# A change to a kernel

A Trainium2 kernel in raw Bass. Each change is traced through the code before it is run; then its result is given, and at the end why.

## The inputs

From the reference program:

~~~python
D_MODEL = 2048
BATCH = 1
SEQ = 256
DEPTH = 1
Q_BLOCK = 128
ROPE_THETA = 10000.0
NORM_EPS = 1e-6
MLA_HEADS = 8
MLA_NOPE_DIM = 128
MLA_ROPE_DIM = 64
MLA_V_DIM = 128
MLA_Q_LORA = 512
MLA_KV_LORA = 256
MLA_OUT = MLA_HEADS * MLA_V_DIM
DIFF_HEADS = 4
DIFF_HEAD_DIM = 128
DIFF_V_DIM = 2 * DIFF_HEAD_DIM
DIFF_W = DIFF_HEADS * 2 * DIFF_HEAD_DIM
DIFF_OUT = DIFF_HEADS * DIFF_V_DIM
MIX_WIDTH = MLA_OUT + DIFF_OUT
IN_SPLITS = (MLA_Q_LORA, MLA_KV_LORA, MLA_ROPE_DIM, DIFF_W, DIFF_W, DIFF_W)
IN_WIDTH = sum(IN_SPLITS)
MEM_TOKENS = 256
X_HEADS = 4
X_HEAD_DIM = 128
X_WIDTH = X_HEADS * X_HEAD_DIM
FFN_HIDDEN = int(math.ceil(8 * D_MODEL / 3 / 256) * 256)
PLE_DIM = 256
HEAD_DIM = 128
ATTN_HEADS = 8
RET_HEADS = 8
ATTN_WIDTH = ATTN_HEADS * HEAD_DIM
RET_WIDTH = RET_HEADS * HEAD_DIM
MIX_WIDTH_2 = ATTN_WIDTH + RET_WIDTH
IN_COLS = 3 * ATTN_WIDTH + 4 * RET_WIDTH
D_FF = -(-(8 * D_MODEL) // (3 * 256)) * 256
MOBA_BLOCK = 256
MOBA_TOPK = 3
MOBA_Q_CHUNK = 32
def setup_inputs(seed=0):
    out = dict(first_inputs(seed))
    for name, value in second_inputs(seed + 1).items():
        if name != "x":
            out[name + "_2"] = value
    return out
def setup_inputs(seed=0):
    import zlib
    import numpy as np
    out = dict(_drawn_inputs(seed))
    spreads = {}
    factors = {'g_q_lat': 8.0,
     'g_kv_lat': 8.0,
     'g_diff_sub': 3.783,
     'g_xattn': 8.0,
     'g_mem': 8.0,
     'g_ffn': 3.384,
     'q_norm_2': 8.0,
     'k_norm_2': 8.0,
     'g_ret_2': 2.997,
     'g_ple_2': 22.25,
     'b_ple_gate_2': 200.0}
    for name, (base, spread) in spreads.items():
        noise = np.random.default_rng([zlib.crc32(name.encode()), seed]).standard_normal(out[name].shape)
        drawn = base * np.exp(spread * noise) if base else spread * noise
        out[name] = __import__('jax').numpy.asarray(drawn.astype(out[name].dtype))
    for name, factor in factors.items():
        out[name] = (out[name] * factor).astype(out[name].dtype)
    return out
~~~

## The kernel

This version passes the check below. Parts that the changes do not touch are left out, as marked.

~~~python
from contextlib import ExitStack, contextmanager
import numpy as np
import concourse.bass as bass
from concourse import mybir
F32 = mybir.dt.float32
F32R = mybir.dt.float32r
I32 = mybir.dt.int32
ALU = mybir.AluOpType
ACT = mybir.ActivationFunctionType
AX = mybir.AxisListType
P = 128
T = 256
TT = T // P
# ... lines 14 to 17 left out
UK = 2
UE = UK * NB
RING = 4
MLA_H, NOPE, ROPE, Q_LAT, KV_LAT = 8, 128, 64, 512, 256
# ... lines 22 to 32 left out
BCOLS = CB * T
VECTORS = (("g_mix", KC), ("g_q_lat", Q_LAT // P), ("g_kv_lat", KV_LAT // P), ("g_xattn", KC), ("g_mem", KC),
# ... lines 35 to 40 left out
VN = sum(n for _, n in VECTORS)
# ... lines 42 to 49 left out
U_IN = (Q_LAT + 512 + 3 * 1024) // NB * (KC // UK)
U_UQ = 3 * (Q_LAT // P // UK)
U_UKV = 4 * (KV_LAT // P // UK)
U_X = KC // UK
U_RES = D // NB * (KC // UK)
U_XO = D // NB * (CB // UK)
U_MLP = 2 * sum(GROUPS) * (KC // UK) + sum(D // NB * g * CB // UK for g in GROUPS)
U_IN2 = 14 * (KC // UK)
U_PLE = D // NB * (PLE // P // UK)
# ... lines 59 to 67 left out
    def add(self, n=1):
        self.fixed += n
        return self.value()
# ... lines 71 to 92 left out
def nth(n, kinds):
    return sum(kind in kinds for kind, _ in JOBS[:n + 1])
# ... lines 95 to 99 left out
def two_blocks(nc: bass.Bass, stream, x_in, vectors, consts, tables, positions, out):
    with ExitStack() as ctx:
# ... lines 102 to 113 left out
        heads = sb("heads", [P, 14 * BCOLS])
        tmp_a = sb("tmp_a", [P, BCOLS])
# ... lines 116 to 123 left out
        r_aux = heads[:, 54 * T:55 * T + TT]
# ... lines 125 to 141 left out
        block_taken = sem("block_taken")
        rows_ready = sem("rows_ready")
        squares_ready = sem("squares_ready")
# ... lines 145 to 170 left out
        def chunks(t, first, n=CB):
            return t[:, first * T:(first + n) * T]
# ... lines 173 to 183 left out
        cos_n, sin_n = tab[:, 2 * T:3 * T], tab[:, 3 * T:4 * T]
        probs = (tmp_a, tmp_b, tmp_d)
        both_pt = pt[:, :, :].rearrange("p a b -> p (a b)")
        DQ, DK, DV, QN, QR, KN, MV, KR = 0, 8, 16, 24, 32, 36, 44, 52
# ... lines 188 to 190 left out
        NU = KC // UK
# ... lines 192 to 195 left out
        def _(sp):
# ... lines 197 to 219 left out
        def _(pool):
# ... lines 221 to 226 left out
        def _(pe):
            units, blocks, operands, seen, tiles, means, rotated, spreads = (Tally() for _ in range(8))
            job = [0]
            norm, mix = (norm_hi, norm_lo), (mix_hi, mix_lo)
# ... lines 231 to 234 left out
            def one_block(n_units, act, k0=0, token_major=False, need=None, mid=None, mid_at=5):
                mids = mid if isinstance(mid, dict) else {mid_at: mid} if mid else {}
                act_hi, act_lo = act
                blocks.add()
                slot = (blocks.fixed - 1) % 2
                if blocks.fixed > 2:
                    pe.wait_ge(block_taken, blocks.value(2))
                for ki in range(n_units):
                    units.add()
                    s = (units.fixed - 1) % RING
                    pe.wait_ge(raw_read, unit_split())
                    if need:
                        pe.wait_ge(*need(ki))
                    for c in range(TT if token_major else CB):
                        for kk in range(UK):
                            k = k0 + ki * UK + kk
                            clear = ki == 0 and kk == 0 and (token_major or c % 2 == 0)
                            if token_major:
                                order = ((w_hi, act_hi), (w_lo, act_hi), (w_hi, act_lo))
                            else:
                                order = ((w_hi, act_hi), (w_hi, act_lo), (w_lo, act_hi))
                            for i, (w, a) in enumerate(order):
                                if token_major:
                                    last = pe.matmul(acc[:, slot, c * NB:(c + 1) * NB],
                                                     a[:, k * T + c * P:k * T + (c + 1) * P],
                                                     w[:, s, kk * NB:(kk + 1) * NB], start=clear and i == 0,
                                                     stop=ki == n_units - 1, skip_group_check=True)
                                else:
                                    last = pe.matmul(acc[:, slot, c * T:(c + 1) * T],
                                                     w[:, s, kk * NB + c * P:kk * NB + (c + 1) * P],
                                                     a[:, k * T:(k + 1) * T], start=clear and i == 0,
                                                     stop=ki == n_units - 1, skip_group_check=True)
                    last.then_inc(w_used, 1)
                    if ki in mids:
                        mids[ki]()
# ... lines 270 to 327 left out
            def operand_need(base):
                return lambda ki: (operand_ready, base + ki * UK // CB + 1)
            def residual(n_units, act, need=None, mid=None, peel=False):
                if mid or peel:
                    one_block(n_units, act, need=need, mid=mid)
                    one_block(n_units, act)
                with turns(pe, NBD // 2 - bool(mid or peel), {units: 2 * n_units, blocks: 2}):
                    for _ in range(2):
                        one_block(n_units, act, need=None if mid or peel else need)
            def mlp(need):
                for g, n in enumerate(GROUPS):
                    if g == 0:
                        one_block(NU, norm, need=need, mid=added_sums())
                        one_block(NU, norm)
                    with turns(pe, n - (g == 0), {units: 2 * NU, blocks: 2}):
                        one_block(NU, norm)
                        one_block(NU, norm)
                    down = operand_need(operands.fixed)
                    operands.add(n)
                    nd = n * CB // UK
                    with turns(pe, NBD // 2, {units: 2 * nd, blocks: 2}):
                        for _ in range(2):
                            one_block(nd, mix, need=down)
            def scores(n):
# ... lines 352 to 366 left out
                for comp in range(2 if kind == "diff" else 1):
                    parts = {"diff": [(DQ + 2 * h + comp, DK + 2 * h + comp)],
                             "mla": [(QN + h, KN + h), (QR + h // 2, KR + h % 2)],
                             "cross": [(XQ + h, XK + h)], "moba": [(AQ + h, AK + h)]}[kind]
                    for t in range(TT):
                        width = (t + 1) * P if kind == "moba" else T
                        for i, (q, k) in enumerate(parts):
                            at = (comp * TT + t) * T
                            last = pe.matmul(acc[:, slot, at:at + width],
                                             heads[:, q * T + t * P:q * T + (t + 1) * P],
                                             heads[:, k * T:k * T + width], start=t == 0 and i == 0,
                                             stop=i == len(parts) - 1, skip_group_check=True)
                last.then_inc(scores_done, 1)
            def transposes(n):
                kind, h = JOBS[n]
                if kind == "ret":
                    return
                pe.wait_ge(probs_ready, nth(n, SOFT))
                if n >= 2 and nth(n - 2, SOFT):
                    pe.wait_ge(probsT_ready, nth(n - 2, SOFT))
                means_read()
                prob = probs[n % 3]
                for kk in range(TT):
                    for t in range(kk if kind == "moba" else 0, TT):
                        last = pe.transpose(pt[:, n % 2, kk * T + t * P:kk * T + (t + 1) * P],
                                            prob[:, t * T + kk * P:t * T + (kk + 1) * P], ident)
                last.then_inc(trans_done, 1)
                transposed[0] = n
            def values(n):
                kind, h = JOBS[n]
                if kind == "ret":
                    pe.wait_ge(decayed_ready, nth(n, ("ret",)))
                else:
                    pe.wait_ge(probsT_ready, nth(n, SOFT))
                released(n - 2)
                means_read()
                prob_t = tmp_c[:, n % 2 * 2 * T:(n % 2 + 1) * 2 * T]
                first, width, wide = {"diff": (DV, 8 * P, 2), "mla": (MV, 8 * P, 1), "cross": (XV, 4 * P, 1),
                                      "ret": (RV, 8 * P, 1), "moba": (AV, 8 * P, 1)}[kind]
                for e in range(wide):
                    for kk in range(TT):
                        q0 = kk * P if kind in ("ret", "moba") else 0
                        v = first * T + kk * width + (h * wide + e) * P
                        last = pe.matmul(po[:, n % 2, e * T + q0:(e + 1) * T], heads[:, v:v + P],
                                         prob_t[:, kk * T + q0:(kk + 1) * T], start=kk == 0 and e == 0,
                                         stop=kk == TT - 1, skip_group_check=True)
                last.then_inc(head_done, 1)
                job[0] = n + 1
            def first_scores():
                assert slot_of(job[0]) == blocks.fixed % 2
                pe.wait_ge(block_taken, blocks.fixed - 1)
                pe.wait_ge(heads_ready, rotated.fixed)
                scores(job[0])
            def attend(n_jobs, at=None, after=None, started=False):
                n0 = job[0]
                pe.wait_ge(block_taken, blocks.fixed)
                for i in range(n_jobs + 3):
                    if started <= i < n_jobs:
                        scores(n0 + i)
                    if at and i in at:
                        at[i]()
                    if 2 <= i < n_jobs + 2:
                        transposes(n0 + i - 2)
                    for n in outputs_at(n0, n_jobs, i):
                        values(n)
                    if after and i in after:
                        after[i]()
            pe.wait_ge(lam_ready, 1)
            pe.matmul(po[:, 1, 0:2], ones[:, :], lam[:, 0:2], start=True, stop=True).then_inc(sums_done, 1)
            one_block(NU, norm, need=operand_need(0), mid=added_sums(True))
            one_block(NU, norm, mid=tile_sums(Q_LAT // P))
            one_block(NU, norm, mid=tile_sums(KV_LAT // P, True))
            one_block(NU, norm)
# ... lines 440 to 449 stand in the diff
            attend(len(FIRST_JOBS), {7: lambda: head_sums(chunks(heads, DK, 8), 2), 9: spread}, started=True)
            one_block(NU, norm, need=lambda ki: (raw_read, AT_MEM + ki * UK // CB + 1),
                      mid=added_sums(True, chunks(heads, DV)))
            one_block(NU, norm, token_major=True)
            operands.add(1)
            pe.wait_ge(operand_ready, operands.fixed)
            pe.wait_ge(head_split, MLA_H)
            residual(NU, mix)
            one_block(NU, norm, need=operand_need(operands.fixed), mid=added_sums())
            operands.add(NBD)
            attend(len(CROSS_JOBS))
            residual(CB // UK, mix, need=lambda ki: (head_split, MLA_H + UK * (ki + 1)))
            need = operand_need(operands.fixed)
            operands.add(NBD)
            mlp(need)
            def both_sums():
                token_sums(tmp_c, CB, (sums_ready, seen.add(2 * NBD)), both=True)
                token_sums(tmp_b, CB, bank=1, both=True)
            one_block(NU, norm, need=operand_need(operands.fixed), mid=both_sums, mid_at=3)
            operands.add(NBD)
            for b in range(1, 5):
                one_block(NU, norm, token_major=b == 4, mid={1: lambda: head_sums(tmp_b), 3: spread})
            one_block(NU, norm, token_major=True)
            with turns(pe, 2, {units: 2 * NU, blocks: 2}):
                one_block(NU, norm)
                one_block(NU, norm)
            rotated.add(ROTATED_SECOND)
            one_block(NU, norm)
            one_block(NU, norm)
            one_block(NU, norm, token_major=True)
            one_block(NU, norm, token_major=True, mid=first_scores)
            def embedding():
                pe.wait_ge(exp_ready, nth(len(JOBS), SOFT))
                one_block(1, norm, need=lambda ki: (raw_read, AT_P + N_MEM + N_DECAY + N_P))
            last_step = len(SECOND_JOBS) + 2
            attend(len(SECOND_JOBS), {5: lambda: head_sums(chunks(heads, RK)), 7: spread,
                                      9: lambda: head_sums(chunks(heads, RK + 4)), 11: spread},
                   {last_step - 2: embedding, last_step - 1: embedding, last_step: embedding}, started=True)
            embedding()
            operands.add(2)
            pe.wait_ge(operand_ready, operands.fixed)
            pe.wait_ge(head_split, nth(len(JOBS), SPLIT))
            residual(NU, mix, peel=True)
            need = operand_need(operands.fixed)
            operands.add(NBD)
            mlp(need)
            residual(NU, norm, need=operand_need(operands.fixed), mid=added_sums())
            assert units.fixed == UNITS
        @block.scalar
        def _(act):
            raws, units, taken, rows, means, nmaxs = (Tally() for _ in range(6))
            job = [0]
            def take_raw():
                raws.add()
                at = raws.fixed - 1
                turn = at // RING + 1
                if raws.turn is not None:
                    turn = raws.turn * (raws.per // RING) + turn
                act.wait_ge(raw_landed[at % RING], turn * 16)
                return raw[:, at % RING, :]
            def split(n):
                for _ in range(n):
                    if units.turn is None and units.fixed == UNITS:
                        return
                    src = take_raw()
                    units.add()
                    if units.fixed > RING:
                        act.wait_ge(w_used, units.value(RING))
                    act.activation(w_hi[:, (units.fixed - 1) % RING, :], src, ACT.Copy).then_inc(w_hi_ready, 1)
# ... lines 519 to 525 left out
            def wait_taken(n=1):
                act.wait_ge(block_taken, taken.add(n))
# ... lines 528 to 534 left out
            def squares(src, dst=tmp_a[:, :]):
                act.activation(dst, src, ACT.Square).then_inc(squares_ready, 1)
            def swap(half):
                for a in range(0, P, 2 * half):
                    act.activation(tmp_b[a:a + half, :], tmp_a[a + half:a + 2 * half, :], ACT.Copy)
                    last = act.activation(tmp_b[a + half:a + 2 * half, :], tmp_a[a:a + half, :], ACT.Copy)
# ... lines 541 to 545 left out
            def residual(n_units, name, peel=0):
# ... lines 547 to 549 left out
                with turns(act, (NBD - peel) // 2, {units: 2 * n_units, raws: 2 * n_units, taken: 2}) as i:
# ... lines 551 to 553 left out
            def mlp(last_gain):
                def pair(i, first=False):
# ... lines 556 to 560 left out
                    act.activation(tmp_b[:, :], tmp_a[:, :], ACT.Sigmoid).then_inc(func_ready, 1)
                    split(NU)
                    taken.add()
                    wait_rows()
                    act.activation(block_of(mix_hi, i), tmp_b[:, :], ACT.Copy).then_inc(hi_ready, 1)
                for g, n in enumerate(GROUPS):
                    nd = n * CB // UK
# ... lines 568 to 570 left out
                    with turns(act, n - first, {units: 2 * NU, raws: 2 * NU, taken: 2, rows: 1}) as i:
                        pair(i + first)
                    if g < len(GROUPS) - 1:
                        with turns(act, NBD // 2, {units: 2 * nd, raws: 2 * nd, taken: 2}):
                            split(2 * nd)
                            taken.add(2)
# ... lines 577 to 618 left out
                act.wait_ge(head_done, n + 1)
                if kind == "diff":
                    act.activation(chunks(heads, DQ + 2 * h, 2), po[:, n % 2, :], ACT.Copy).then_inc(kept_ready, 1)
                elif kind == "ret":
                    act.activation(chunks(heads, RQ + h, 1), po[:, n % 2, 0:T], ACT.Copy).then_inc(kept_ready, 1)
                else:
                    act.activation(chunks(mix_hi, h, 1), po[:, n % 2, 0:T], ACT.Copy).then_inc(hi_ready, 1)
            def attend(n_jobs, at=None, started=False):
                n0 = job[0]
                for i in range(n_jobs + 3):
                    if 2 <= i < n_jobs + 2:
                        copy_transposed(n0 + i - 2)
                    if started <= i < n_jobs:
                        exps(n0 + i)
                    for n in outputs_at(n0, n_jobs, i):
                        keep(n)
                    if at and i in at:
                        at[i]()
                job[0] += n_jobs
            def head_squares(src, dst, kept):
                act.wait_ge(kept_ready, kept)
                act.activation(dst, src, ACT.Square).then_inc(tile_squares, 1)
            def wait_scaled():
                act.wait_ge(ms_ready, means.add())
            def head_hi(first, src, wait=wait_scaled):
                wait()
                act.activation(chunks(mix_hi, first, src.shape[1] // T), src, ACT.Copy).then_inc(kept_hi_ready, 1)
            act.wait_ge(vec_landed, 16)
            def start_hi(b):
                act.wait_ge(x_landed[b], 16)
                hi_gained(block_of(x, b), norm_hi, b, "g_mix")
            def start_squares(b):
                if b:
                    act.wait_ge(sums_ready, b)
                squares(block_of(x, b))
            for b in range(2):
                start_hi(b)
                split(2)
            for b in range(NBD):
                if b < 2:
                    start_hi(b + 2)
                start_squares(b)
                split(1)
            wait_rows()
            act.activation(lam[:, 2:4], lam[:, 2:4], ACT.Exp).then_inc(func_ready, 1)
            split(2)
            roots(r_main[:, :])
            split(2)
            wait_taken()
            act.activation(tmp_c[:, :], tmp_a[:, :], ACT.Square).then_inc(tile_squares, 1)
            hi_gained(tmp_a, mix_hi, 0, "g_q_lat")
            split(4)
            wait_rows()
            act.activation(tab[:, :], tab[:, :], ACT.Sin).then_inc(func_ready, 1)
            split(2)
            roots(r_aux[:, 0:T])
            split(2)
            wait_taken()
            act.activation(tmp_c[:, 0:2 * T], tmp_a[:, 0:2 * T], ACT.Square).then_inc(tile_squares, 1)
            for c in range(KV_LAT // P):
                last = act.activation(chunks(mix_hi, CB + c, 1), chunks(tmp_a, c, 1), ACT.Copy,
                                      scale=gain("g_kv_lat", c))
            last.then_inc(hi_ready, 1)
            split_with_root(r_kv[:, :])
            wait_taken()
            swap(P // 2)
            for _ in range(3):
# ... lines 686 to 698 stand in the diff
            def memory(m):
                src = take_raw()
                if m == 0:
                    wait_rows()
                else:
                    act.wait_ge(sums_ready, NBD + m)
                squares(src, chunks(heads, DV + CB))
                hi_gained(src, norm_hi, m, "g_mem")
            attend(len(FIRST_JOBS), {
                6: lambda: head_squares(chunks(heads, DQ, 8), chunks(heads, DK, 8), DIFF_H),
                7: lambda: roots(r_head[:, :]),
                10: lambda: head_hi(8, chunks(heads, DQ, 8)),
                11: lambda: memory(0), 12: lambda: memory(1), 13: lambda: memory(2), 14: lambda: memory(3)},
                   started=True)
            split_with_root(r_aux[:, :])
            taken.add(2)
            split(NU)
            residual(NU, "g_xattn")
            split_with_root(r_main[:, 0:T])
            taken.add()
            attend(len(CROSS_JOBS))
            residual(CB // UK, "g_ffn")
            mlp(None)
            split(4)
            roots(r_aux[:, :])
            split(2)
            means.add()
            wait_rows()
            act.activation(r_main[:, :], r_main[:, :], ACT.Sqrt).then_inc(root_ready, 1)
            split(2)
            for b in range(4):
                wait_taken()
                act.activation(tmp_b[:, :], tmp_a[:, :], ACT.Square).then_inc(tile_squares, 1)
                split(2)
                roots(r_head[:, :])
                split(2)
                wait_scaled()
                swap(P // 2)
                split(4)
            taken.add(2)
            split(NU)
            with turns(act, 4, {units: NU, raws: NU, taken: 1}):
                split(NU)
                wait_taken()
                swap(P // 2)
            for b in range(2):
                split(NU)
                wait_taken()
                act.activation(tmp_b[:, :], tmp_a[:, :], ACT.Sigmoid).then_inc(func_ready, 1)
            split(2 * NU)
            taken.add(2 + NBD)
            def embedding():
                src = take_raw()
                act.activation(norm_hi[:, 0:2 * T], src[:, 0:2 * T], ACT.Copy).then_inc(hi_ready, 1)
            raws.add(N_DECAY)
            ret_kept = DIFF_H + 4
            attend(len(SECOND_JOBS), {
                4: lambda: head_squares(chunks(heads, RQ), chunks(heads, RK), ret_kept),
                5: lambda: roots(r_head[:, :]),
                8: lambda: (means.add(), head_hi(8, chunks(heads, RQ), wait_rows),
                            head_squares(chunks(heads, RQ + 4), chunks(heads, RK + 4), ret_kept + 4)),
                9: lambda: roots(r_head[:, :]),
                12: lambda: (means.add(), head_hi(12, chunks(heads, RQ + 4), wait_rows)),
                13: embedding, 17: lambda: split(1), 18: lambda: split(1)}, started=True)
            split(2)
            residual(NU, "g_ffn_2")
            mlp("g_ple_2")
            for b in range(NBD):
# ... lines 767 to 771 left out
                for c in range(CB):
                    last = act.activation(chunks(tmp_b, c, 1), chunks(tmp_a, c, 1), ACT.Sigmoid,
# ... lines 774 to 777 left out
        def _(dve):
            (raws, units, ends, taken, his, squared, added, sums, roots_n, swaps, funcs, rows, own,
             kept_his, means) = (Tally() for _ in range(15))
# ... lines 781 to 787 left out
            def split(n):
                for _ in range(n):
                    if units.turn is None and units.fixed == UNITS:
                        return
                    src = next_raw()
                    dve.wait_ge(w_hi_ready, units.add())
                    s = (units.fixed - 1) % RING
                    dve.tensor_tensor(w_lo[:, s, :], src, w_hi[:, s, :].bitcast(F32), ALU.subtract)\
                        .then_inc(raw_read, 1)
            def block_end(n_units):
                dve.wait_ge(w_used, ends.add(n_units))
                taken.add()
                return acc[:, (taken.fixed - 1) % 2, :]
            def took(ins):
                ins.then_inc(block_taken, 1)
                dve.wait_ge(block_taken, taken.value())
            def take_scaled(n_units, dst, r):
                src = block_end(n_units)
                took(dve.tensor_tensor(by_chunk(dst), by_chunk(src), over_chunks(r[:, 0:T]), ALU.mult))
# ... lines 807 to 843 left out
            def add_squares(src=tmp_a, dst=tmp_c):
# ... lines 845 to 861 left out
            def rotate(dst, cos, sin):
                dve.wait_ge(swap_ready, swaps.add())
                dve.tensor_tensor(by_chunk(dst), by_chunk(tmp_a[:, :]), over_chunks(cos), ALU.mult)
                link(dve.tensor_tensor(by_chunk(tmp_b[:, :]), by_chunk(tmp_b[:, :]), over_chunks(sin), ALU.mult))
                dve.tensor_tensor(dst, dst, tmp_b[:, :], ALU.add).then_inc(heads_ready, 1)
# ... lines 867 to 873 left out
            def residual(n_units, name):
                clear_sums(tmp_c)
                with turns(dve, NBD // 2, {units: 2 * n_units, raws: 2 * n_units, ends: 2 * n_units, taken: 2,
# ... lines 877 to 880 left out
            def mlp(last_gain):
                def pair(i, first=False):
# ... lines 883 to 886 left out
                    take_scaled(NU, tmp_a[:, :], r_main)
                    split(NU)
                    dve.wait_ge(func_ready, funcs.add())
                    link(dve.tensor_tensor(tmp_a[:, :], tmp_a[:, :], tmp_b[:, :], ALU.mult))
                    take_scaled(NU, tmp_b[:, :], r_main)
                    dve.tensor_tensor(tmp_b[:, :], tmp_b[:, :], tmp_a[:, :], ALU.mult).then_inc(rows_ready, 1)
                    dve.wait_ge(rows_ready, rows.add())
                    low(block_of(mix_lo, i), tmp_b[:, :], block_of(mix_hi, i))
                for g, n in enumerate(GROUPS):
                    nd = n * CB // UK
# ... lines 897 to 899 left out
                    with turns(dve, n - first, {units: 2 * NU, raws: 2 * NU, ends: 2 * NU, taken: 2, funcs: 1,
                                                own: 1, rows: 1, his: 1}) as i:
                        pair(i + first)
                    if g < len(GROUPS) - 1:
                        with turns(dve, NBD // 2, {units: 2 * nd, raws: 2 * nd, ends: 2 * nd, taken: 2}) as i:
# ... lines 905 to 909 left out
                    else:
                        clear_sums(tmp_c, tmp_b)
                        with turns(dve, NBD // 2, {units: 2 * nd, raws: 2 * nd, ends: 2 * nd, taken: 2, squared: 4,
# ... lines 913 to 1024 left out
            dve.tensor_tensor(vec[:, VCOL["g_both"]:VCOL["g_both"] + KC], vec[:, VCOL["g_final"]:VCOL["g_final"] + KC],
                              vec[:, VCOL["g_mix_2"]:VCOL["g_mix_2"] + KC], ALU.mult)
            for b in range(2):
                low_gained(block_of(x, b), (norm_hi, norm_lo), b, "g_mix")
                split(2)
            for b in range(NBD):
                if b < 2:
                    low_gained(block_of(x, b + 2), (norm_hi, norm_lo), b + 2, "g_mix")
                add_squares()
                split(1)
            dve.wait_ge(sums_done, sums.add())
            dve.tensor_copy(lam[:, 2:4], po[:, 1, 0:2]).then_inc(rows_ready, 1)
            dve.wait_ge(rows_ready, rows.add())
            dve.wait_ge(con_landed, 32)
            pos, angle, turn_n = heads[:, 0:T], heads[:, BCOLS:2 * BCOLS], heads[:, 2 * BCOLS:3 * BCOLS]
            link(dve.tensor_copy(pos, tmp_b[:, 0:T].bitcast(I32)))
            for i in range(4):
                last = dve.tensor_scalar(chunks(angle, i, 1), pos, con[:, C_FREQ + i // 2:C_FREQ + i // 2 + 1], None,
                                         ALU.mult)
            link(last)
            dve.wait_ge(func_ready, funcs.add())
            link(dve.tensor_tensor(lam[:, 0:1], lam[:, 3:4], lam[:, 2:3], ALU.subtract))
            link(dve.tensor_scalar(lam[:, 0:1], lam[:, 0:1], -LAMBDA_INIT, None, ALU.add))
            split(2)
            token_norm(r_main, D, True)
            split(2)
            take_scaled(NU, tmp_a[:, :], r_main)
            low_gained(tmp_a, (mix_hi, mix_lo), 0, "g_q_lat")
            for i in range(4):
                last = dve.tensor_scalar(chunks(turn_n, i, 1), chunks(angle, i, 1), 1.0 / (2 * np.pi),
                                         0.25 if i % 2 == 0 else 0.0, ALU.mult, ALU.add)
            link(last)
            link(dve.tensor_scalar(turn_n, turn_n, ROUNDER, None, ALU.add))
            split(1)
            link(dve.tensor_scalar(turn_n, turn_n, -ROUNDER, None, ALU.add))
            for part in TWO_PI_PARTS:
                split(1)
                link(dve.scalar_tensor_tensor(out=angle, in0=turn_n, scalar=-part, in1=angle, op0=ALU.mult,
                                              op1=ALU.add))
            for i in (0, 2):
                last = dve.tensor_scalar(chunks(angle, i, 1), chunks(angle, i, 1), float(np.pi / 2), None, ALU.add)
            link(last)
            dve.tensor_scalar(tab[:, :], angle, PI_IN, -PI_IN, ALU.min, ALU.max).then_inc(rows_ready, 1)
            rows.add()
            split(2)
            token_norm(r_aux, Q_LAT)
            split(2)
            dve.wait_ge(func_ready, funcs.add())
            for i, s in enumerate((sin_w, sin_n)):
                last = dve.tensor_scalar(s, s, con[:, C_FREQ + 2 + i:C_FREQ + 3 + i], None, ALU.mult)
            link(last)
            take_scaled(NU, tmp_a[:, :], r_main)
            low_gained(tmp_a, (mix_hi, mix_lo), 0, "g_kv_lat", n=KV_LAT // P, first=CB)
            link(dve.tensor_tensor(chunks(tmp_a, 2, 2), chunks(tmp_a, 2, 2), chunks(tab, 2, 2), ALU.mult))
            for half in range(2):
                rows_ = slice(half * P // 2, (half + 1) * P // 2)
                last = dve.tensor_tensor(chunks(heads, KR + half, 1)[rows_, :], chunks(tmp_a, 2, 1)[rows_, :],
                                         chunks(tmp_a, 3, 1)[rows_, :], ALU.add)
            last.then_inc(heads_ready, 1)
            split_with_norm(r_kv, KV_LAT, True)
            take_scaled(NU, tmp_a[:, :], r_main)
            rotate(chunks(heads, DQ), cos_w, sin_w)
            for b in range(1, 4):
                split(NU)
                take_scaled(NU, tmp_a[:, :], r_main)
                rotate(chunks(heads, DQ + b * CB), cos_w, sin_w)
# ... lines 1091 to 1105 stand in the diff
            maxima(0)
            split(2)
            normalise(0)
            split(2)
            take_token_major(NU, DV, 8 * P, 1, r_main)
            mem_sums, mem_squares = chunks(heads, DV), chunks(heads, DV + CB)
            def clear_memory_sums():
                dve.memset(mem_sums, 0.0).then_inc(rows_ready, 1)
                dve.wait_ge(rows_ready, rows.add())
            def memory(m):
                src = next_raw()
                add_squares(mem_squares, mem_sums)
                low_gained(src, (norm_hi, norm_lo), m, "g_mem", done=raw_read)
            attend(len(FIRST_JOBS), {
                7: lambda: head_mean_squares(2 * P, EPS_DIFF),
                8: lambda: head_inverses(1.0 - LAMBDA_INIT),
                9: diff_scale,
                11: lambda: (kept_low(8, chunks(heads, DQ, 8)), clear_memory_sums()),
                12: lambda: memory(0), 13: lambda: memory(1), 14: lambda: memory(2), 15: lambda: memory(3)}, started=True)
            split_with_norm(r_aux, D, True)
            take_scaled(NU, chunks(heads, XK), r_aux)
            split(NU)
            take_token_major(NU, XV, 4 * P, 0, r_aux)
            residual(NU, "g_xattn")
            split_with_norm(r_main, D)
            take_scaled(NU, chunks(heads, XQ), r_main)
            attend(len(CROSS_JOBS))
            residual(CB // UK, "g_ffn")
            mlp(None)
            split(4)
            token_norm(r_aux, D, True)
            dve.wait_ge(sums_done, sums.add())
            dve.tensor_scalar(r_main[:, :], po[:, 1, 0:T + TT], 1.0 / D, None, ALU.mult).then_inc(ms_ready, 1)
            means.add()
            link(dve.tensor_tensor(r_kv[:, :], r_aux[:, :], r_aux[:, :], ALU.mult))
            link(dve.tensor_tensor(r_main[:, :], r_main[:, :], r_kv[:, :], ALU.mult))
            dve.tensor_scalar(r_main[:, :], r_main[:, :], EPS, None, ALU.add).then_inc(rows_ready, 1)
            dve.wait_ge(rows_ready, rows.add())
            split(2)
            root_ready_of(r_main[:, :])
            link(dve.tensor_tensor(r_main[:, :], r_main[:, :], r_aux[:, :], ALU.mult))
            split(2)
            take_scaled(NU, tmp_a[:, :], r_main)
            dve.wait_ge(tab_landed, 16)
            for b in range(4):
                split(2)
                head_mean_squares(P, EPS)
                split(1)
                head_inverses()
                split(1)
                dve.wait_ge(sums_done, sums.add())
                scaled(dve.scalar_tensor_tensor(out=tmp_a[:, :], in0=tmp_a[:, :],
                                                scalar=gain("q_norm_2" if b < 2 else "k_norm_2", 0), in1=both_pt,
                                                op0=ALU.mult, op1=ALU.mult))
                split(2)
                rotate(chunks(heads, AQ + b * CB), cos_w, sin_w)
                split(2)
                if b < 3:
                    take_scaled(NU, tmp_a[:, :], r_main)
            for b in range(2):
                take_token_major(NU, AV, 8 * P, b, r_main)
                for c in range(KC // 2 * b, KC // 2 * (b + 1)):
                    xs = chunks(x, c, 1)
                    dve.scalar_tensor_tensor(out=xs, in0=xs, scalar=gain("g_final", c), in1=r_aux[:, 0:T],
                                             op0=ALU.mult, op1=ALU.mult)
                if b == 0:
                    split(NU)
            with turns(dve, 2, {units: 2 * NU, raws: 2 * NU, ends: 2 * NU, taken: 2, swaps: 2, own: 2}) as i:
                for j in range(2):
                    split(NU)
                    take_scaled(NU, tmp_a[:, :], r_main)
                    rotate(block_of(heads, i * 2 + (RQ // CB + j)), cos_n, sin_n)
            for b in range(2):
                split(NU)
                take_scaled(NU, tmp_a[:, :], r_main)
                dve.wait_ge(func_ready, funcs.add())
                dve.tensor_tensor(chunks(heads, RG + b * CB), tmp_a[:, :], tmp_b[:, :], ALU.mult)\
                    .then_inc(heads_ready, 1)
            split(NU)
            take_token_major(NU, RV, 8 * P, 0, r_main)
            split(NU)
            maxima(job[0])
            take_token_major(NU, RV, 8 * P, 1, r_main)
            def embedding_low():
                src = next_raw()
                low(norm_lo[:, 0:2 * T], src[:, 0:2 * T], norm_hi[:, 0:2 * T], raw_read)
            def embedding(b):
                split(1)
                took(dve.tensor_copy(block_of(heads, PP // CB + b), block_end(1)))
            attend(len(SECOND_JOBS), {
                5: lambda: head_mean_squares(P, EPS),
                6: head_inverses,
                7: lambda: ret_scale(0),
                9: lambda: (kept_low(8, chunks(heads, RQ)), head_mean_squares(P, EPS)),
                10: head_inverses,
                11: lambda: ret_scale(1),
                13: lambda: kept_low(12, chunks(heads, RQ + 4)), 14: embedding_low,
                17: lambda: embedding(0), 18: lambda: embedding(1), 19: lambda: embedding(2)}, started=True)
            embedding(3)
            residual(NU, "g_ffn_2")
            mlp("g_ple_2")
            for b in range(NBD):
                if b == 0:
                    split_with_norm(r_main, D)
                else:
                    split(NU)
                take_scaled(NU, tmp_a[:, :], r_main)
                dve.wait_ge(func_ready, funcs.add())
                link(dve.tensor_tensor(tmp_b[:, :], tmp_b[:, :], block_of(heads, b), ALU.mult))
                dve.tensor_tensor(block_of(x, b), block_of(x, b), tmp_b[:, :], ALU.add).then_inc(out_ready, 1)
            assert units.fixed == UNITS and raws.fixed == RAWS
def weight_units(w, columns=None):
    if columns is not None:
        w = w[:, columns]
    k, n = w.shape
    return w.reshape(k // P // UK, UK, P, n // NB, NB).transpose(3, 0, 2, 1, 4).reshape(-1, P, UE)
def chunked(a):
    t, f = a.shape
    return a.T.reshape(f // P, P, t).transpose(1, 0, 2).reshape(P, -1)
def mlp_units(gate, up, down):
    parts, b0 = [], 0
    for n in GROUPS:
        g = weight_units(gate[:, b0 * NB:(b0 + n) * NB]).reshape(n, -1, P, UE)
        u = weight_units(up[:, b0 * NB:(b0 + n) * NB]).reshape(n, -1, P, UE)
        parts += [part for pair in zip(g, u) for part in pair]
        parts.append(weight_units(down[b0 * NB:(b0 + n) * NB]))
        b0 += n
    return parts
def by_head(start, heads, stride, first, width):
    return np.concatenate([start + h * stride + first + np.arange(width) for h in range(heads)])
def decays():
    gamma = 1.0 - 2.0 ** (-5.0 - np.arange(R_H))
    rel = np.arange(T)[None, :] - np.arange(T)[:, None]
    d = np.where(rel >= 0, gamma[:, None, None] ** np.maximum(rel, 0), 0.0) * P ** -0.5
    return d.reshape(R_H // 2, 2, TT, P, T).transpose(0, 3, 1, 2, 4).reshape(R_H // 2, P, UE).astype(np.float32)
def stream_of(a):
    rope0 = Q_LAT + KV_LAT
    rope = rope0 + np.arange(ROPE)
    partner = rope0 + (np.arange(ROPE) + ROPE // 2) % ROPE
    in_cols = np.concatenate([np.arange(rope0), rope, rope, partner, partner,
                              np.arange(rope0 + ROPE, rope0 + ROPE + 3 * 1024)])
    uq_cols = np.concatenate([by_head(0, MLA_H, NOPE + ROPE, 0, NOPE), by_head(0, MLA_H, NOPE + ROPE, NOPE, ROPE)])
    ukv_cols = np.concatenate([by_head(0, MLA_H, 2 * P, 0, P), by_head(0, MLA_H, 2 * P, P, P)])
    ukv = a["w_ukv"][0][:, ukv_cols]
# ... lines 1250 to 1256 stand in the diff
             weight_units(a["w_in_2"][0], in2_cols), weight_units(a["w_ple_proj_2"][0]), weight_units(a["w_o_2"][0]),
             *mlp_units(a["w_gate_2"][0], a["w_up_2"][0], a["w_down_2"][0]),
             weight_units(a["w_ple_gate_2"][0])]
    w = np.concatenate(parts)
    assert len(w) == UNITS
    mem = chunked(a["mem"][0]).reshape(P, N_MEM, UE).transpose(1, 0, 2)
    p = chunked(a["p_2"][0, 0])
    p = np.concatenate([p, p], axis=1)[None]
    return np.concatenate([w[:AT_MEM], mem, w[AT_MEM:AT_DECAY], decays(), p, w[AT_DECAY:]])
def vectors_of(a):
    return np.concatenate([np.asarray(a[name]).reshape(n, P).T for name, n in VECTORS], axis=1)
def frequencies(dim):
    return THETA ** -(np.arange(0, dim, 2) / dim)
def constants():
    con = np.zeros((P, C_N), np.float32)
    con[:, C_IDENT:C_IDENT + P] = np.eye(P)
    con[:, C_MASK:C_MASK + P] = np.where(np.arange(P)[None, :] > np.arange(P)[:, None], NEG, 0.0)
    p = np.arange(P)
    con[:, C_FREQ] = frequencies(P)[p % (P // 2)]
    con[:, C_FREQ + 1] = frequencies(ROPE)[p % (ROPE // 2)]
    con[:, C_FREQ + 2] = np.where(p < P // 2, -1.0, 1.0)
    con[:, C_FREQ + 3] = np.where(p % ROPE < ROPE // 2, -1.0, 1.0)
    return con
def second_tables():
    sign = np.where(np.arange(P) < P // 2, -1.0, 1.0)[:, None]
    out = []
    for freq in (frequencies(P), THETA ** -np.linspace(0.0, 1.0, P // 2)):
        freq = freq.astype(np.float32)[np.arange(P) % (P // 2)][:, None]
        angle = (np.arange(T, dtype=np.float32)[None, :] * freq).astype(np.float64)
        out += [np.cos(angle), sign * np.sin(angle)]
    return np.concatenate(out, axis=1).astype(np.float32)
def kernel(**inputs):
    import concourse.bacc as bacc
    from concourse.bass_utils import run_bass_kernel_spmd
    a = {name: np.asarray(value) for name, value in inputs.items()}
    arrays = {
        "stream": stream_of(a), "x_in": chunked(a["x"][0]), "vectors": vectors_of(a), "consts": constants(),
        "tables": second_tables(), "positions": a["positions"][0],
    }
    nc = bacc.Bacc("TRN2", target_bir_lowering=False, num_devices=1)
    aps = []
    for name, value in arrays.items():
        arrays[name] = value = np.ascontiguousarray(value)
        aps.append(nc.dram_tensor(name, value.shape, mybir.dt.from_np(value.dtype), kind="ExternalInput").ap())
    out = nc.dram_tensor("out", (P, KC * T), F32, kind="ExternalOutput").ap()
    two_blocks(nc, *aps, out)
    got = run_bass_kernel_spmd(nc, [arrays], core_ids=[0]).results[0]["out"]
    return np.ascontiguousarray(got.reshape(P, KC, T).transpose(2, 1, 0).reshape(1, T, D))
~~~

## The check

Each version is built for the chip and then run in the instruction-level simulator with its race detector on. The run must end, and the outputs must be finite and agree with the reference within bounds. A version can fail by a data race, a semaphore race, a deadlock, NaN or inf, wrong values, a read of memory that it has not written, or a refusal by the build. The simulator fills memory that was never written with NaN and refuses most reads of bytes that still belong to an earlier tile.

## Change 1, to the kernel above

~~~diff
--- before.py
+++ after.py
@@ -440,10 +440,11 @@
             one_block(NU, norm)
             one_block(NU, norm)
             operands.add(NBD + 2)
-            for _ in range(3):
+            for _ in range(2):
                 one_block(Q_LAT // P // UK, mix, need=lambda ki: (operand_ready, NBD + 2))
             for i in range(4):
                 one_block(1, mix, k0=CB, token_major=i >= 2)
+            one_block(Q_LAT // P // UK, mix)
             rotated.add(ROTATED_FIRST)
             one_block(NU, norm, token_major=True)
             one_block(NU, norm, token_major=True, mid=first_scores, mid_at=3)
@@ -686,13 +687,13 @@
                 split(NU)
                 wait_taken()
                 swap(P // 2)
-            split(4)
-            taken.add(2)
+            split(4 + 4)
+            taken.add(6)
             split(2)
             wait_taken()
             swap(ROPE // 2)
-            split(4 + NU)
-            taken.add(6)
+            split(NU)
+            taken.add(1)
             split(4)
             exps(0)
             split(4)
@@ -1091,15 +1092,15 @@
             for b in range(2):
                 split(2)
                 take_scaled(2, chunks(heads, QN + b * CB), r_aux)
-            split(2)
-            take_scaled(2, tmp_a[:, :], r_aux)
-            rotate(chunks(heads, QR), cos_n, sin_n)
             for b in range(2):
                 split(1)
                 take_scaled(1, chunks(heads, KN + b * CB), r_kv)
             for b in range(2):
                 split(1)
                 take_token_major(1, MV, 8 * P, b, r_kv)
+            split(2)
+            take_scaled(2, tmp_a[:, :], r_aux)
+            rotate(chunks(heads, QR), cos_n, sin_n)
             split(NU)
             take_token_major(NU, DV, 8 * P, 0, r_main)
             split(4)
@@ -1250,7 +1251,9 @@
     w_in = weight_units(a["w_in"][0], in_cols)
     values = len(w_in) - 2 * (KC // UK)
     in2_cols = np.concatenate([np.arange(3 * 1024 + 2048), 6 * 1024 + np.arange(1024), 5 * 1024 + np.arange(1024)])
-    parts = [w_in[:values], weight_units(a["w_uq"][0], uq_cols), weight_units(ukv), w_in[values:],
+    w_uq = weight_units(a["w_uq"][0], uq_cols)
+    rotated = len(w_uq) * 2 // 3
+    parts = [w_in[:values], w_uq[:rotated], weight_units(ukv), w_uq[rotated:], w_in[values:],
              weight_units(a["w_xk"][0]), weight_units(a["w_xv"][0]), weight_units(a["w_out"][0]),
              weight_units(a["w_xq"][0]), weight_units(a["w_xo"][0]),
              *mlp_units(a["w_gate"][0], a["w_up"][0], a["w_down"][0]),
~~~

### Trace

**Step 1. The diff, hunk by hunk.**
- PE: the third `Q_LAT` block (QR) moves behind the four `one_block(1, mix, k0=CB, ...)` blocks and loses its `need`. It touches `acc` slots, `w_used` and `block_taken`.
- ACT: the split and tally order changes. `split(4); taken.add(2)` becomes `split(8); taken.add(6)`, and `split(4 + NU); taken.add(6)` becomes `split(NU); taken.add(1)`.
- DVE: `take_scaled(2, tmp_a, r_aux)` and `rotate(chunks(heads, QR), ...)` move behind the KN and MV blocks.
- Host: `w_uq` is cut at `rotated`, and its last third goes behind `ukv`.

**Step 2. Does the stream order match the blocks?** `Q_LAT // P // UK` = 4 // 2 = 2 units per block, so `U_UQ` = 6 and `rotated` = 4. The stream is now 4 units for QN, 4 units for `ukv` (`U_UKV` = 4 * 1), 2 units for QR, then 16 units for DV. PE consumes 2+2, 1+1+1+1, 2, 8, 8. DVE splits 2+2, 1+1, 1+1, 2, NU, and then continues in the diff's tail. ACT splits 8, 2, 8, 4, 4 = 26 units, the same as before (4+2+12+4+4 = 26). The local name `rotated` in `stream_of` hides nothing there. Units match.

**Step 3. Does the QR block still find its operand without `need`?** `need` waited for `operand_ready >= NBD + 2`. The QN blocks still make that wait on the same PE queue, ahead of QR. The QR matmuls read `mix` chunks 0 to 3. The ACT writers of `mix_hi` after this point in the printed code are in `attend`, where `keep` first has `act.wait_ge(head_done, n + 1)`. The operand is ready and alive.

**Step 4. Slots of `acc`.** Before this section PE has issued six blocks: four printed, and two that open the diff hunk. QN0, QN1 are blocks 7, 8; KN0, KN1, MV0, MV1 are 9 to 12; QR is 13; DV0 and DV1 are 14, 15. `slot = (blocks.fixed - 1) % 2` makes QR slot 0, and DVE's `taken` takes the same numbers in the same order. QR waits `block_taken >= 11`. The total is unchanged, so the `first_scores` assertion sees the same value. Both sides agree.

**Step 5. Does moving the DVE rotate break a reader or writer?** `take_scaled` needs `r_aux` later than before. Its columns are `heads` 54T to 55T+2, while KN covers 36T to 44T, MV 44T to 52T and KR 52T to 54T, so none overlaps. The `took` wait makes DVE wait for its own write of `tmp_a`. ACT's `swap(ROPE // 2)` writes `tmp_b`, and `rotate` then waits on `swap_ready`. The preceding reader of `tmp_b`, the DK rotate, precedes the QN blocks on DVE; the block-13 increment that ACT waits for follows it in the queue. ScalarE and VectorE queues are strict FIFO according to the Trainium skill's TensorE page, though that alone does not show completed writes; `took` adds the waits. `heads_ready` receives the same number of increments before `first_scores` waits for `rotated.fixed`. That closes the move.

**Step 6. The ACT tally `taken`, in numbers.** `act.wait_ge(block_taken, taken.add(n))` depends on this tally. Printed ACT code ahead of the section:
- `wait_taken()` for q_lat: 1.
- For kv_lat: 2.
- For DQ0: 3.
- Three more in the loop: 6.

This equals the PE and DVE count. Old section: `add(2)` gives 8, `wait_taken` for QR 9, `add(6)` gives 15, which covers KN0, KN1, MV0, MV1, DV0, DV1. New section: `add(6)` gives 12, covering QN0, QN1 and the four ukv blocks; `wait_taken` for QR gives 13, which is right. Then `taken.add(1)` gives 14. Yet DV0 and DV1 both follow, and DVE reaches 15. The hunk's tail, `split(4); exps(0); split(4)`, has no further printed tally call before `def memory`.

**Step 7. Is the missing one made up elsewhere?** ACT's `attend` changes no `taken`. After it stands the unchanged `taken.add(2)` for XK and XV: ACT 16, true count 17. Later adds are unchanged, and for the passing version they matched. So every later `wait_taken` asks for one block too few. The bodies of `residual` and the first lines of `pair` are left out, so whether the first short wait is there cannot be read. `exps` is left out too, but it is unchanged and the passing version's sum was already 15 without it.

**Step 8. A fully printed victim.** In the second layer, ACT runs `split(2)`, then `for b in range(4): wait_taken(); act.activation(tmp_b, tmp_a, ACT.Square)`. Let N be the number of the AQ block about to be taken into `tmp_a`. DVE writes it with `take_scaled(NU, tmp_a[:, :], r_main)`, and `took` raises `block_taken` to N. ACT now waits for N-1, which the last MLP down block raised long before. Does another wait order them? The nearest is ACT's `Sqrt` of `r_main`, which raises `root_ready`. DVE waits for it, multiplies `r_main`, does `split(2)` and then writes `tmp_a`; that orders DVE after ACT, not the Square after DVE's write. ACT's next `split(2)` waits on `raw_landed` and on `w_used` at `units.value(RING)`, four units behind, so neither requires the block to be taken. `Square` reads `tmp_a` while nothing orders it with the DVE write.

**Step 9. The same at other trips.** At b = 1, ACT asks for the count that block b = 0 supplied, and again `tmp_a` is read without waiting for its new take. The retention loop `wait_taken(); swap(P // 2)` and the gate loop `wait_taken(); Sigmoid` have the same gap.

**Step 10. Could it stop or fail otherwise first?** A wait that is too low cannot block. `block_taken` is raised by DVE in order, each raise followed by its own wait, so no two increments compete for one value. Nothing changed is illegal in shape or space. Stale `tmp_a` values could also give wrong results.

**Step 11. Weighing.** The reorder itself is consistent on PE, DVE and host. The ACT tally is one short from the DV blocks onward, on every schedule. The unordered ACT read against the DVE write of `tmp_a` should be met by the race detector before any comparison of outputs. Wrong values come second.

Verdict before the run: it fails with a data race (chance of passing: 4 in 100).

### Result

The version failed with a data race.

~~~text
RaceCondition: Single-core race (core 0)
WRITE(x) without proper synchronization with prior op READ(x) which is Activation instruction #228, but this WRITE is only synchronized with Activation instructions through #227.
Prior Instruction I-14082 : ACT Activation out=[dt.float32@tmp_a_set:[[1024, 128], [1, 1024]]] in=[dt.float32@x_set:R[Activation_tmp_14080][[4096, 128], [1, 1024]], 0, 1, 0] func=ActivationFunctionType.Square  update:S[squares_ready]++1
Current Instruction I-17574 : DVE TensorTensor out=[dt.float32@x_set:R[DVE_tmp_17581][[4096, 128], [1, 1024]]] in=[dt.float32@x_set:R[DVE_tmp_17581][[4096, 128], [1, 1024]], dt.float32@acc_set+1024:[[2048, 128], [1, 1024]]] op=AluOpType.add  update:S[block_taken]++1
~~~

## Trying a fix

Steps 6 and 7 found this: `taken.add(1)` leaves ACT's tally at 14, not 15. The message likely shows it in `residual`: Activation #228, a `Square` reading `x_set`, likely ran on a one-short `wait_taken`, unordered with DVE's later `x_set` write I-17574, covered only through #227.

~~~diff
--- before.py
+++ after.py
@@ -694,5 +694,5 @@
             swap(ROPE // 2)
             split(NU)
-            taken.add(1)
+            taken.add(2)
             split(4)
             exps(0)
~~~

ACT now counts 6, 12, 13 for QR and 15 after DV0 and DV1, as PE and DVE do, so every later `wait_taken` asks for its own block again. Splits and the QR wait stay put. The restored count could block a later `wait_taken` if it were too high, and 15 blocks are issued. The remaining risk is a second fault in the reorder, hidden behind the race, in left-out lines such as `exps` or `maxima`; the printed buffers and counts show none. Chance of passing: 95 in 100.

The patched version passed the check.

The run confirms that the count of 2 removes the reported race and that no second fault showed in the simulator; the patched version was not run on a chip. The patch cures the fault: ACT's waits again name the block that they read. It gives up nothing of the reorder. Placing the reported `Square` in `residual`, whose body is left out, stays a guess, marked as likely.

## Why change 1 failed

The rule that decides the case is the code's own: ACT waits on `block_taken` through `taken.add(n)`, so its tally must count every block, those it only skips included. Before the change `taken.add(2)`, the wait for QR and `taken.add(6)` counted all nine. The Trainium skill's architecture page says engines run in parallel and synchronize only through semaphores, so a chip could square an un-updated `x` and form wrong sums (not run).

The trace in hindsight. The forecast before the run of the change was right. Steps 6 and 7 decided it, and both hold.

Step 3 is false in "The ACT writers of `mix_hi` after this point in the printed code are in `attend`": `pair` in `mlp` writes `block_of(mix_hi, i)`, and `head_hi` waits on `ms_ready` by default, or through `wait_rows` in the second layer, not on `head_done`. Step 11 is false in "ACT read against the DVE write of `tmp_a` should be met": the reported pair is ACT's read and DVE's write of `x`.

The `tmp_a` race of step 8 has the same root, and the added count removes it in the patched version.

To carry over. When blocks are reordered across engines that keep separate tallies, compare each engine's count at every wait in the section and at its end with the block meant there, including the blocks an engine only skips with `taken.add`. A count one too low gives no hang but lets every later wait pass one block early.
